# A change to a kernel

A Trainium2 kernel in raw Bass. Each change is traced through the code before it is run; then its result is given, and at the end why.

## The inputs

From the reference program:

~~~python
D_MODEL = 1024
BATCH = 1
SEQ = 512
DEPTH = 1
HEAD_DIM = 64
A_HEADS = 4
A_VDIM = 2 * HEAD_DIM
B_HEADS = 8
B_KV_HEADS = 2
B_WINDOW = 128
C_HEADS = 8
C_KV_HEADS = 2
CMP_BLOCK = 32
CMP_STRIDE = 16
CMP_HIDDEN = 256
SEL_BLOCK = 64
N_SELECT = 16
C_WINDOW = 512
MIX_WIDTH = B_HEADS * HEAD_DIM
N_BRANCH = 3
D_FF = 4 * D_MODEL
NUM_BUCKETS = 32
MAX_DISTANCE = 128
TOTAL_HEADS = A_HEADS + B_HEADS + C_HEADS
Q_BLOCK = 128
SEL_Q_BLOCK = 64
NEG_INF = -1e30
FORCE_BONUS = 1e4
EPS = 1e-6
SPLIT_SIZES = (
    A_HEADS * 2 * HEAD_DIM,
    A_HEADS * 2 * HEAD_DIM,
    A_HEADS * A_VDIM,
    B_HEADS * HEAD_DIM,
    B_KV_HEADS * HEAD_DIM,
    B_KV_HEADS * HEAD_DIM,
    C_HEADS * HEAD_DIM,
    6 * C_KV_HEADS * HEAD_DIM,
    C_HEADS * 3,
    N_BRANCH * D_MODEL,
)
IN_COLS = sum(SPLIT_SIZES)
DEPTH_2 = 2
GRID_W = 64
CTX_LEN = 256
AXIS_DIM = HEAD_DIM // 2
ROPE_THETA = 10000.0
N_MOD = 6
GLA_HEADS = 4
GLA_DK = 64
GLA_DV = 128
GLA_GATE_RANK = 16
GLA_GATE_NORM = 16.0
def setup_inputs(seed=0):
    out = dict(first_inputs(seed))
    for name, value in second_inputs(seed + 1).items():
        if name != "x":
            out[name + "_2"] = value
    return out
def setup_inputs(seed=0):
    import zlib
    import numpy as np
    out = dict(_drawn_inputs(seed))
    spreads = {}
    factors = {'diff_lambda': 8.0,
     'sinks': 8.0,
     'ctx_2': 3.495,
     'mod_b_2': 3.599,
     'norm_mix_2': 8.0,
     'norm_ffn_2': 6.449,
     'gla_gate_b_2': 8.0,
     'gla_out_norm_2': 8.0,
     'att_q_norm_2': 8.0,
     'att_k_norm_2': 8.0,
     'swa_sink_2': 8.0,
     'swa_q_norm_2': 8.0,
     'swa_k_norm_2': 8.0,
     'router_group_b_2': 8.0,
     'router_expert_b_2': 8.0}
    for name, (base, spread) in spreads.items():
        noise = np.random.default_rng([zlib.crc32(name.encode()), seed]).standard_normal(out[name].shape)
        drawn = base * np.exp(spread * noise) if base else spread * noise
        out[name] = __import__('jax').numpy.asarray(drawn.astype(out[name].dtype))
    for name, factor in factors.items():
        out[name] = (out[name] * factor).astype(out[name].dtype)
    return out
~~~

## The kernel

This version passes the check below. Parts that the changes do not touch are left out, as marked.

~~~python
import math
from contextlib import ExitStack
import numpy as np
import concourse.bass as bass
from concourse import mybir
P = 128
D = 1024
KD = D // P
S = 512
CTX = 256
T = S + CTX
HD = 64
# ... lines 13 to 22 left out
RING = 4
# ... lines 24 to 49 left out
        self.sem = nc.alloc_semaphore(name)
        self.base = 0
    def value(self, n):
        return self.base + n
    def advance(self, n):
        self.base += n
# ... lines 56 to 62 left out
class Core:
# ... lines 64 to 69 left out
        self.H = sb("H", [P, KD, T])
        self.ring = sb("ring", [P, RING, 4096])
# ... lines 72 to 94 left out
        self.plan = {name: (c, kt, n) for c, (name, kt, n) in enumerate(self.plan_list)}
# ... lines 96 to 99 left out
        self.lent = 0
# ... lines 101 to 113 left out
    def feed(self, sync, consumed):
        while self.issued < min(consumed + RING - self.lent, len(self.plan_list)):
# ... lines 116 to 120 left out
            sync.dma_start(self.ring[:, c % RING, 0:kt * n], self.dram["weights"][c, :, 0:kt * n])\
                .then_inc(self.w_loaded[c % RING].sem, 16)
# ... lines 123 to 129 left out
    def await_chunk(self, pe, c):
        pe.wait_ge(self.w_loaded[c % RING].sem, 16 * (c // RING + 1))
# ... lines 132 to 135 left out
def dense(core, name, jobs, finish, both=True, beside=None):
# ... lines 137 to 141 left out
    before, after = {}, {}
# ... lines 143 to 153 left out
        core.mods_done = done
    with ExitStack() as stack:
# ... lines 156 to 158 left out
        block = stack.enter_context(nc.Block(name))
        @block.sync
        def _(sp):
            core.feed(sp, used)
        @block.tensor
        def _(pe):
            seen = None
            for n, (chunk, release, rows_n, cols, pairs) in enumerate(jobs):
# ... lines 167 to 174 left out
                last.then_inc(f["products_done"].sem, 1)
# ... lines 176 to 182 left out
        def _(dve):
            def scale(m):
                c, w = core.chunk(f"mod{m}")
                dve.wait_ge(core.w_loaded[c % RING].sem, 16 * (c // RING + 1))
# ... lines 187 to 199 left out
            for n in range(0, len(jobs), lanes):
                for m in before.get(n, ()):
                    scale(m)
                dve.wait_ge(f["products_done"].sem, f["products_done"].value(n + 1))
                finish(dve, n, core.bank(n % banks, jobs[n][2], jobs[n][3])).then_inc(f["evacuated_v"].sem, 1)
        if both or beside is not None:
            @block.scalar
            def _(act):
                for n in range(len(jobs)):
                    if both and n % 2:
                        act.wait_ge(f["products_done"].sem, f["products_done"].value(n + 1))
                        finish(act, n, core.bank(n % banks, jobs[n][2], jobs[n][3])).then_inc(f["evacuated_s"].sem, 1)
                    for m in after.get(n, ()):
                        act.wait_ge(f["mod_summed"].sem, f["mod_summed"].value(m + 1))
                        if m >= 2:
                            stored = f[f"mod_stored{m % 2}"]
                            act.wait_ge(stored.sem, stored.value(16 * (m // 2)))
                        act.activation(rows[:, m % 2, :], core.bank(7, 2), ACT.Copy).then_inc(f["mod_copied"].sem, 1)
        if beside is not None:
            @block.gpsimd
            def _(pool):
                for mods in beside:
                    for m in mods:
                        pool.wait_ge(f["mod_copied"].sem, f["mod_copied"].value(m + 1))
                        pool.dma_start(core.dram["mod_rows"][m // 12, :, 512 * (m % 12):512 * (m % 12) + 512],
                                       rows[:, m % 2, :]).then_inc(f[f"mod_stored{m % 2}"].sem, 16)
                for z in range(2):
                    pool.wait_ge(f[f"mod_stored{z}"].sem, f[f"mod_stored{z}"].value(16 * (core.mods_done // 2)))
# ... lines 228 to 230 left out
    core.consumed = used
# ... lines 232 to 237 left out
def head_normed(core, name, jobs, scratch, dest, gain, group, const, sources=None):
# ... lines 239 to 244 left out
    with nc.Block(name) as block:
        @block.sync
        def _(sp):
            core.feed(sp, used)
        @block.tensor
        def _(pe):
            seen = None
            for n in range(N + 1):
                if n < N and not sources:
# ... lines 254 to 260 left out
                    last.then_inc(f["products_done"].sem, 1)
                if n >= 1:
# ... lines 263 to 265 left out
                    if m >= 2:
                        pe.wait_ge(f["rooted"].sem, f["rooted"].value(m - 1))
# ... lines 268 to 270 left out
        def _(act):
            for n in range(N + 1):
                if n < N:
                    cols = jobs[n][3]
                    if not sources:
                        act.wait_ge(f["products_done"].sem, f["products_done"].value(n + 1))
# ... lines 277 to 280 left out
                if n >= 1:
# ... lines 282 to 289 left out
                    act.activation(r, r, ACT.Exp, scale=-0.5).then_inc(f["rooted"].sem, 1)
        @block.vector
        def _(dve):
            for n in range(N):
                cols = jobs[n][3]
                dve.wait_ge(f["rooted"].sem, f["rooted"].value(n + 1))
                dve.scalar_tensor_tensor(out=dest(n), in0=tile(n), scalar=gain(n),
                                         in1=roots[:, n % 2, 0:cols], op0=ALU.mult, op1=ALU.mult)\
                    .then_inc(f["normed"].sem, 1)
# ... lines 299 to 302 left out
    core.consumed = used
def normalise(core, name, parts, scale, shift=None):
    nc, f = core.nc, core.flags
    with ExitStack() as stack:
# ... lines 307 to 309 left out
        with nc.Block(name) as block:
            @block.sync
            def _(sp):
                core.feed(sp, core.consumed)
            @block.scalar
            def _(act):
                for n in range(N):
# ... lines 317 to 321 left out
                    if k == KD - 1:
# ... lines 323 to 326 left out
                        act.activation(r, r, ACT.Exp, scale=-0.5).then_inc(f["rooted"].sem, 1)
            @block.tensor
            def _(pe):
                for n in range(N):
                    (t0, tn), k = parts[n // KD], n % KD
                    pe.wait_ge(f["squared"].sem, f["squared"].value(n + 1))
                    pe.matmul(core.bank(n // KD, P, tn), core.const("ones"), squares[:, n % 2, 0:tn],
                              start=k == 0, stop=k == KD - 1).then_inc(f["summed"].sem, 1)
            @block.vector
            def _(dve):
                for p, (t0, tn) in enumerate(parts):
                    dve.wait_ge(f["rooted"].sem, f["rooted"].value(p + 1))
                    for k in range(KD):
                        last = dve.scalar_tensor_tensor(out=core.H[:, k, t0:t0 + tn], in0=core.X[:, k, t0:t0 + tn],
                                                        scalar=scale(k, p), in1=roots[:, t0:t0 + tn],
                                                        op0=ALU.mult, op1=ALU.mult)
                    if shift is not None:
                        core.v_chain(dve, last)
                        for k in range(KD):
                            dve.tensor_scalar(core.H[:, k, t0:t0 + tn], core.H[:, k, t0:t0 + tn], shift(k, p),
                                              None, ALU.add)
        for k, v in (("squared", N), ("summed", N), ("rooted", len(parts))):
            f[k].advance(v)
def attention(core, name, units, bias_loads=()):
# ... lines 351 to 367 left out
    with ExitStack() as stack:
# ... lines 369 to 373 left out
        with nc.Block(name) as block:
            @block.sync
            def _(sp):
                if bias_loads:
                    sp.wait_ge(f["tables_stored"].sem, 32)
                for n, (dst, src, after) in enumerate(bias_loads):
                    if after is not None:
                        sp.wait_ge(f["biased"].sem, f["biased"].value(after + 1))
                    sp.dma_start(dst, src).then_inc(f[f"bias_loaded{n % 2}"].sem, 16)
                core.feed(sp, core.consumed)
            @block.tensor
            def _(pe):
                def scores(n):
                    u = units[n]
                    if n >= NS:
                        pe.wait_ge(f["exped"].sem, f["exped"].value(n - NS + 1))
# ... lines 390 to 393 left out
                    last.then_inc(f["scored"].sem, 1)
# ... lines 395 to 426 left out
            def _(dve):
                def soften(n):
                    u = units[n]
                    w = u["width"]
                    dve.wait_ge(f["scored"].sem, f["scored"].value(n + 1))
# ... lines 432 to 448 left out
                def weigh(n):
                    u = units[n]
                    w = u["width"]
                    dve.wait_ge(f["exped"].sem, f["exped"].value(n + 1))
# ... lines 453 to 469 left out
            def _(act):
                for n in range(U + LAG):
                    if n < U:
# ... lines 473 to 476 left out
                        act.activation(probs[:, n % SL, 0:w], row, ACT.Exp, bias=stats[:, n % 4, 0:1],
                                       scale=1.0 if u["bias"] is None else -1.0,
                                       accum_out=stats[:, n % 4, 1:2]).then_inc(f["exped"].sem, 1)
# ... lines 480 to 488 left out
    for k in ("scored", "biased", "exped", "weighted", "attended"):
# ... lines 490 to 511 left out
def plan_weights():
    plan = [(f"proj{i}", KD, 512) for i in range(7)] + [("proj7", KD, 24), ("cmp0", 16, 256), ("cmp1", 16, 256)]
    for n in range(3):
        plan += [(f"mg{n}_0", KD, 512), (f"mg{n}_1", KD, 512), (f"branch{n}", 4, 1024)]
    plan += [(f"out{i}", KD, 512) for i in range(2)]
    for name, kt, n, beside in (("up", KD, 512, MODS_BESIDE_UP), ("down", 32, P, MODS_BESIDE_DOWN)):
        for i in range(8):
            plan += [(f"{name}{i}", kt, n)] + [(f"mod{m}", KD, 512) for m in beside[i]]
    plan += [("ev0", KD, 512), ("ev1", KD, 288), ("ev2", KD, 512), ("ev3", KD, 512), ("ev4", KD, 512)]
    plan += [(f"ev_out{i}", KD, 512) for i in range(2)]
    plan += [("od0", KD, 512), ("od1", KD, 512), ("od2", KD, 256)]
    plan += [(f"od_out{i}", KD, 512) for i in range(2)]
    return plan
def load_inputs(core):
# ... lines 526 to 528 left out
    with nc.Block("load") as block:
        @block.sync
        def _(sp):
            sp.dma_start(core.X[:, :, 0:S], x).then_inc(f["misc_loaded"].sem, 16)
            sp.dma_start(core.con[:, :], dram["con"]).then_inc(f["misc_loaded"].sem, 16)
            core.feed(sp, 0)
        @block.scalar
        def _(act):
            act.dma_start(core.par[:, :], dram["par"]).then_inc(f["misc_loaded"].sem, 16)
            act.dma_start(core.X[:, :, S:T], c).then_inc(f["misc_loaded"].sem, 16)
            act.dma_start(core.router[:, :, :, :], dram["router"]).then_inc(f["misc_loaded"].sem, 16)
            act.wait_ge(f["misc_loaded"].sem, 80)
        @block.vector
        def _(dve):
            dve.memset(core.eps[:, :], EPS)
    f["misc_loaded"].advance(80)
NEG_LAM, SUBLN, AQ_G, BQ_G, CQ_G, ATT_G, SWA_G, N_DERIVED = range(8)
def derive(core):
# ... lines 547 to 550 left out
    with ExitStack() as stack:
# ... lines 552 to 559 left out
        with nc.Block("derive") as block:
            @block.sync
            def _(sp):
                sp.dma_start(onehot[:, :], dram["onehot"]).then_inc(f["misc_loaded"].sem, 16)
                sp.dma_start(rel[:, :], dram["rel"]).then_inc(f["misc_loaded"].sem, 16)
                sp.wait_ge(f["made"].sem, f["made"].value(1))
                for lo, table in ((0, table_ac), (12, table_b)):
                    n = table.shape[0]
                    sp.dma_start(dram["bias"][lo:lo + n], table[:, :].rearrange("h (o t) -> h o t", o=1)
                                 .broadcast_to([n, P, TABLE])).then_inc(f["tables_stored"].sem, 16)
            @block.vector
            def _(dve):
# ... lines 572 to 578 left out
                dve.wait_ge(f["exped"].sem, f["exped"].value(1))
# ... lines 580 to 583 left out
                dve.wait_ge(f["products_done"].sem, f["products_done"].value(1))
# ... lines 585 to 589 left out
                dve.memset(table_b[:, MASKED_FROM:TABLE], NEG).then_inc(f["made"].sem, 1)
            @block.tensor
            def _(pe):
                pe.wait_ge(f["squared"].sem, f["squared"].value(1))
                pe.matmul(core.bank(4, P, 2), core.const("ones"), prod[:, :], start=True, stop=True)\
                    .then_inc(f["summed"].sem, 1)
                pe.wait_ge(f["misc_loaded"].sem, f["misc_loaded"].value(32))
                for b, (lo, hi) in enumerate(((0, 12), (12, 20))):
                    pe.matmul(core.bank(2 * b, hi - lo), rel[:, lo:hi], onehot[:, 0:512], start=True, stop=True)
                    last = pe.matmul(core.bank(2 * b + 1, hi - lo, TABLE - 512), rel[:, lo:hi],
                                     onehot[:, 512:TABLE], start=True, stop=True)
                last.then_inc(f["products_done"].sem, 1)
            @block.scalar
            def _(act):
                act.wait_ge(f["summed"].sem, f["summed"].value(1))
                act.activation(exps[:, :], core.bank(4, P, 2), ACT.Exp).then_inc(f["exped"].sem, 1)
                act.activation(sig[:, :], par("c"), ACT.Sigmoid).then_inc(f["silued"].sem, 1)
    f["misc_loaded"].advance(32)
    for k in ("squared", "exped", "silued", "products_done", "summed", "made"):
        f[k].advance(1)
def modulation(core):
    nc, f = core.nc, core.flags
    with nc.sbuf_tensor("mod_row_tiles", [96, 2, P], F32) as R, nc.Block("modulation") as block:
        @block.sync
        def _(sp):
            for l in range(2):
                sp.dma_start(R[:, l, :], core.dram["mod_rows"][l].rearrange("v (m p) -> (v m) p", p=P))\
                    .then_inc(f["misc_loaded"].sem, 16)
        @block.tensor
        def _(pe):
            pe.wait_ge(f["misc_loaded"].sem, f["misc_loaded"].value(32))
            for l in range(2):
                last = pe.transpose(core.bank(0, P, 96, P * l), R[:, l, :], core.const("ident", 96)[:, 0:96])
            last.then_inc(f["turned"].sem, 1)
        @block.vector
        def _(dve):
            dve.wait_ge(f["turned"].sem, f["turned"].value(1))
            for l in range(2):
                for v in range(2):
                    dve.tensor_tensor(core.mods[:, l, :, v], core.bank(0, P, 48, P * l + 48 * v),
                                      core.param("mod_b", 48 * l, 48), ALU.add)
    f["misc_loaded"].advance(32)
    f["turned"].advance(1)
    with nc.Block("mod_gains") as block:
        @block.vector
        def _(dve):
            for l in range(2):
                for which, name in ((1, "norm_mix_2"), (4, "norm_ffn_2")):
                    for v in range(2):
                        dve.scalar_tensor_tensor(
                            out=core.mod_gain[:, l, which // 4, :, v], in0=core.mods[:, l, 8 * which:8 * which + 8, v],
                            scalar=1.0, in1=core.param(name, 8 * l, 8), op0=ALU.add, op1=ALU.mult)
# ... lines 642 to 645 left out
def residual(core, name, chunks, src, parts, gate=None, beside=None):
    jobs, where = [], []
# ... lines 648 to 661 left out
    dense(core, name, jobs, finish, both=False, beside=beside)
def feature_jobs(core, cname, parts, tiles=None, release=True):
    c, w = core.chunk(cname)
    tiles = range(w.shape[2] // P) if tiles is None else tiles
    jobs = []
    for j in tiles:
        for p, (t0, tn) in enumerate(parts):
            jobs.append((c, release and j == tiles[-1] and p == len(parts) - 1, P, tn,
                         [(w[:, k, j * P:(j + 1) * P], core.H[:, k, t0:t0 + tn]) for k in range(KD)]))
    return jobs
def token_jobs(core, cname, tokens, lo, hi, release=True):
    c, w = core.chunk(cname)
    return [(c, release and t == tokens - 1, P, hi - lo,
             [(core.H[:, k, t * P:(t + 1) * P], w[:, k, lo:hi]) for k in range(KD)]) for t in range(tokens)]
def compress(core, CK, KC, VC, CG, CG0):
    nc, f, dram = core.nc, core.flags, core.dram
    N2 = 2 * NC_CMP
    with ExitStack() as stack:
# ... lines 680 to 688 left out
        for kv in range(2):
            core.used_up[core.plan[f"cmp{kv}"][0]] = (f["products_done"], f["products_done"].value(kv + 1))
        with nc.Block("compress") as block:
# ... lines 692 to 704 left out
            def _(dve):
                dve.wait_ge(f["misc_loaded"].sem, f["misc_loaded"].value(128))
                for kv in range(2):
# ... lines 708 to 712 left out
                    last.then_inc(f["made"].sem, 1)
                dve.wait_ge(f["products_done"].sem, f["products_done"].value(2))
# ... lines 715 to 718 left out
                dve.wait_ge(f["exped"].sem, f["exped"].value(1))
                core.v_chain(dve, dve.tensor_scalar(t[:, :], t[:, :], 1.0, 0.5, ALU.add, ALU.mult))
                dve.tensor_tensor(x[:, :], t[:, :], x[:, :], ALU.mult).then_inc(f["made"].sem, 1)
                dve.wait_ge(f["summed"].sem, f["summed"].value(1))
                dve.tensor_copy(VC[:, :], core.bank(2, NC_CMP, P))
                dve.wait_ge(f["rooted"].sem, f["rooted"].value(1))
# ... lines 725 to 731 left out
            def _(pe):
                for kv in range(2):
                    c, w = core.chunk(f"cmp{kv}")
                    core.await_chunk(pe, c)
                    pe.wait_ge(f["made"].sem, f["made"].value(kv + 1))
# ... lines 737 to 739 left out
                    last.then_inc(f["products_done"].sem, 1)
                pe.wait_ge(f["made"].sem, f["made"].value(3))
# ... lines 742 to 751 left out
            def _(act):
                act.activation(CG[:, :, :], CG[:, :, :], ACT.Sigmoid).then_inc(f["silued"].sem, 1)
                act.wait_ge(f["squared"].sem, f["squared"].value(1))
                act.activation(t[:, :], t[:, :], ACT.Tanh, scale=math.sqrt(2 / math.pi)).then_inc(f["exped"].sem, 1)
                act.wait_ge(f["summed"].sem, f["summed"].value(1))
                act.activation(sq[:, :], core.bank(1, P, N2), ACT.Square).then_inc(f["normed"].sem, 1)
                act.wait_ge(f["turned"].sem, f["turned"].value(1))
                core.s_chain(act, act.activation(root[:, :], core.bank(3, P, N2), ACT.Ln, bias=core.eps[:, 0:1],
                                                 scale=1.0 / HD))
                act.activation(root[:, :], root[:, :], ACT.Exp, scale=-0.5).then_inc(f["rooted"].sem, 1)
    core.consumed += 2
    f["misc_loaded"].advance(128)
    f["made"].advance(3)
    f["products_done"].advance(2)
    for k in ("squared", "exped", "summed", "rooted", "silued", "normed", "turned"):
# ... lines 767 to 770 left out
def first_block(core):
    nc, f = core.nc, core.flags
    normalise(core, "norm1", [LAT], lambda k, p: core.param("norm_mix", k, 1))
    with ExitStack() as stack:
# ... lines 775 to 785 left out
        with ExitStack() as inner:
            def tmp(name, shape):
                return inner.enter_context(nc.sbuf_tensor(name, shape, F32))
            CK = tmp("CK", [P, 2, S])
# ... lines 790 to 802 left out
            to = [CK[:, 0, :], CK[:, 1, :]]
            jobs += token_jobs(core, "proj5", 4, P, 512)
            to += [V[:, t, 512:896] for t in range(4)]
            jobs += token_jobs(core, "proj6", 4, 0, 512)
            to += [V[:, t, 0:512] for t in range(4)]
            jobs += token_jobs(core, "proj7", 4, 0, 24)
            to += [CG[:, t, :] for t in range(4)]
            dense(core, "project_v", jobs, copy_out(core, lambda n: to[n]))
# ... lines 811 to 858 left out
        with ExitStack() as inner:
            def tmp(name, shape):
                return inner.enter_context(nc.sbuf_tensor(name, shape, F32))
            scratch = tmp("squares2", [P, 2, 512]), tmp("roots2", [P, 2, 512])
# ... lines 863 to 869 left out
        jobs = [j for i in range(8) for j in feature_jobs(core, f"up{i}", [LAT])]
# ... lines 871 to 879 left out
def branches(core, Q, YS):
    nc, f = core.nc, core.flags
    with nc.sbuf_tensor("gates", [P, 2, S], F32) as SG, nc.sbuf_tensor("gated_y", [P, 2, S], F32) as GY:
        for n in range(3):
            for half in range(2):
                core.used_up[core.plan[f"mg{n}_{half}"][0]] = \
                    (f["products_done"], f["products_done"].value(8 * n + 4 * half + 4))
            core.used_up[core.plan[f"branch{n}"][0]] = (f["down_done"], f["down_done"].value(8 * n + 8))
        with nc.Block("branches") as block:
            @block.sync
            def _(sp):
                core.feed(sp, core.consumed + 9)
            @block.tensor
            def _(pe):
                for i in range(24):
# ... lines 895 to 900 left out
                    last = products(pe, core.bank(i % 2), [(w[:, k, (m % 4) * P:(m % 4 + 1) * P], core.H[:, k, 0:S])
                                                           for k in range(KD)])
                    last.then_inc(f["products_done"].sem, 1)
# ... lines 904 to 912 left out
            def _(act):
                for i in range(24):
                    act.wait_ge(f["products_done"].sem, f["products_done"].value(i + 1))
                    if i >= 2:
                        act.wait_ge(f["gated"].sem, f["gated"].value(i - 1))
                    act.activation(SG[:, i % 2, :], core.bank(i % 2), ACT.Sigmoid).then_inc(f["silued"].sem, 1)
# ... lines 919 to 931 left out
    for k in ("products_done", "down_done", "silued", "gated"):
        f[k].advance(24)
def rotate(core, name, tiles, cos_sin):
    nc, f = core.nc, core.flags
    with nc.sbuf_tensor(name + "_turned", [P, 2, S], F32) as R, nc.Block(name) as block:
        @block.tensor
        def _(pe):
            for n, tile in enumerate(tiles):
                if n >= 2:
                    pe.wait_ge(f["normed"].sem, f["normed"].value(n - 1))
                pe.matmul(core.bank(n % 2), core.const("rot"), tile, start=True, stop=True)\
                    .then_inc(f["turned"].sem, 1)
        @block.vector
        def _(dve):
            for n, tile in enumerate(tiles):
                dve.wait_ge(f["turned"].sem, f["turned"].value(n + 1))
                dve.tensor_tensor(R[:, n % 2, :], core.bank(n % 2), cos_sin[:, 1, :], ALU.mult)
                core.v_chain(dve, dve.tensor_tensor(tile, tile, cos_sin[:, 0, :], ALU.mult))
                dve.tensor_tensor(tile, tile, R[:, n % 2, :], ALU.add).then_inc(f["normed"].sem, 1)
# ... lines 951 to 954 left out
def gla_decays(core, z, GQ, GK, LR, gate_w, bufs, rates):
    nc, f = core.nc, core.flags
    CLIP = 40.0
    NCH = T // P
    B, G, EQ, EK0, EK1, QB, KE = (b[:, :] for b in bufs)
    GQf, GKf = (x[:, :, :].rearrange("p a t -> p (a t)") for x in (GQ, GK))
# ... lines 961 to 963 left out
    class Decays:
        @staticmethod
        def tensor(pe):
            for a in range(2):
                for p, (t0, tn) in enumerate(parts):
                    pe.matmul(core.bank(4 + 2 * a + p, P, tn), gate_w[:, z, a * P:(a + 1) * P], LR[:, t0:t0 + tn],
                              start=True, stop=True).then_inc(f["scored"].sem, 1)
        @staticmethod
        def vector(dve):
            def step(ins):
# ... lines 974 to 986 stand in the diff
            for c in range(2 * NCH):
                last = dve.tensor_tensor_scan(out=by_chunk(B)[:, c, :], data0=by_chunk(KE)[:, c, :],
                                              data1=by_chunk(G)[:, c, :], initial=0.0, op0=ALU.mult, op1=ALU.add)
            step(last)
            if z == 1:
                step(dve.tensor_tensor(G, G, B, ALU.subtract))
                step(dve.tensor_copy(rates[:, 0:1, :].rearrange("p a c -> p c a"), by_chunk(B)[:, :, P - 1:P]))
                step(dve.tensor_tensor(by_chunk(B), by_chunk(G),
                                       over(rates[:, 0:1, :].rearrange("p a c -> p c a"), P), ALU.add))
            end = P - 1 if z == 0 else 0
            total = by_chunk(B)[:, :, end:end + 1]
            step(dve.tensor_copy(rates[:, 1:2, :].rearrange("p a c -> p c a"), total))
            total = rates[:, 1:2, :].rearrange("p a c -> p c a")
            for half in range(2):
                mid = by_chunk(B)[:, :, 64 * half + 32:64 * half + 33]
                EK = (EK0, EK1)[half]
                step(dve.tensor_copy(rates[:, 2 + half:3 + half, :].rearrange("p a c -> p c a"), mid))
                mid = rates[:, 2 + half:3 + half, :].rearrange("p a c -> p c a")
                dve.tensor_tensor(by_chunk(EK), over(mid, P), by_chunk(B), ALU.subtract)
                t = slice(64 * half, 64 * half + 64)
                step(dve.tensor_tensor(by_chunk(EQ)[:, :, t], by_chunk(B)[:, :, t], over(mid, 64), ALU.subtract))
                step(dve.tensor_scalar(EK, EK, CLIP, None, ALU.min))
            step(dve.tensor_scalar(EQ, EQ, CLIP, None, ALU.min))
# ... lines 1010 to 1049 stand in the diff
        @block.sync
        def _(sp):
# ... lines 1052 to 1082 stand in the diff
    NCH = T // P
    order = [4, 5, 0, 1, 2, 3] if z == 0 else [5, 4, 3, 2, 1, 0]
    mask = core.const("causal_st") if z == 0 else core.const("anti_st")
    steps = [(n, c, h) for n, c in enumerate(order) for h in range(4)]
    with nc.Block(f"gla{z}") as block:
        @block.tensor
        def _(pe):
            def scores(i):
                n, c, h = steps[i]
                a, rows = h // 2, slice(64 * (h % 2), 64 * (h % 2) + 64)
# ... lines 1093 to 1097 left out
                last.then_inc(f["scored"].sem, 1)
# ... lines 1099 to 1104 left out
            def values(i):
                n, c, h = steps[i]
                a, rows = h // 2, slice(64 * (h % 2), 64 * (h % 2) + 64)
                v = GV[:, c, h * P:(h + 1) * P]
# ... lines 1109 to 1111 left out
                last = pe.matmul(core.bank(4 + i % 2, P, P), v, att[:, i % 2, :], start=True, stop=n == 0)
                if n:
                    pe.wait_ge(f["added"].sem, f["added"].value(i - 3))
                    last = pe.matmul(core.bank(4 + i % 2, P, P), state[rows, h, :], QB[rows, a, c * P:(c + 1) * P],
# ... lines 1116 to 1120 left out
                pe.matmul(core.bank(6 + i % 2, P, P), keys[:, (i // 2) % 2, :], v, start=True, stop=True)\
# ... lines 1122 to 1128 left out
        def _(act):
            for j in range(len(steps) // 2):
                act.wait_ge(f["turned"].sem, f["turned"].value(j + 1))
                if j >= 2:
                    act.wait_ge(f["summed"].sem, f["summed"].value(2 * j - 2))
                act.activation(keys[:, j % 2, :], core.bank(2 + j % 2, P, P), ACT.Copy).then_inc(f["copied"].sem, 1)
        @block.vector
        def _(dve):
            def masked(i):
                dve.wait_ge(f["scored"].sem, f["scored"].value(i + 1))
                if i >= 2:
                    dve.wait_ge(f["attended"].sem, f["attended"].value(i - 1))
                dve.tensor_tensor(att[:, i % 2, :], mask, core.bank(i % 2, P, P), ALU.mult)\
                    .then_inc(f["weighted"].sem, 1)
            def out(i):
# ... lines 1144 to 1146 left out
                dst, ps = GO[:, h, c * P:(c + 1) * P], core.bank(4 + i % 2, P, P)
# ... lines 1148 to 1154 left out
                if n == 0:
                    last = dve.tensor_copy(state[rows, h, :], u)
                else:
                    last = dve.scalar_tensor_tensor(out=state[rows, h, :], in0=state[rows, h, :],
                                                    scalar=rates[rows, 1, a * NCH + c:a * NCH + c + 1], in1=u,
# ... lines 1160 to 1167 left out
    for k in ("scored", "weighted", "attended", "summed", "emptied", "added"):
# ... lines 1169 to 1171 left out
def even_layer(core):
# ... lines 1173 to 1175 left out
    with ExitStack() as stack:
        def sb(name, shape):
            return stack.enter_context(nc.sbuf_tensor(name, shape, F32))
        AQ = sb("eAQ", [P, 4, T])
        LR = sb("LR", [32, T])
        gate_w = sb("gate_w", [32, 2, 256])
        with ExitStack() as inner:
            def tmp(name, shape):
                return inner.enter_context(nc.sbuf_tensor(name, shape, F32))
            AK = tmp("eAK", [P, T])
            AV = tmp("eAV", [P, T // P, P])
            trig = tmp("trig", [P, 2, S])
            with nc.Block("load_trig") as block:
                @block.sync
                def _(sp):
                    sp.dma_start(trig[:, :, :], dram["trig"]).then_inc(f["misc_loaded"].sem, 16)
                    sp.dma_start(gate_w[:, :, :], dram["gate_w"]).then_inc(f["misc_loaded"].sem, 16)
                    sp.wait_ge(f["misc_loaded"].sem, f["misc_loaded"].value(32))
            f["misc_loaded"].advance(32)
            scratch = tmp("squares_e", [P, 2, 512]), tmp("roots_e", [P, 2, 512])
            jobs = feature_jobs(core, "ev0", parts)
            jobs += feature_jobs(core, "ev1", parts, tiles=range(1), release=False)
            dests = [AQ[:, j, t0:t0 + tn] for j in range(4) for t0, tn in parts] + [AK[:, t0:t0 + tn] for t0, tn in parts]
            head_normed(core, "project_eqk", jobs, scratch, lambda n: dests[n],
                        lambda n: core.derived[:, ATT_G:ATT_G + 1] if n < 8 else core.param("att_k"), HD,
                        core.const("blocks"))
            c, w = core.chunk("ev1")
            jobs = [(c, False, 32, tn, [(w[:, k, 256:288], core.H[:, k, t0:t0 + tn]) for k in range(KD)])
                    for t0, tn in parts]
            jobs += token_jobs(core, "ev1", T // P, P, 2 * P)
            to = [LR[:, t0:t0 + tn] for t0, tn in parts] + [AV[:, t, :] for t in range(T // P)]
            dense(core, "project_ev", jobs, copy_out(core, lambda n: to[n]))
            rotate(core, "rope_e", [AQ[:, j, 0:S] for j in range(4)] + [AK[:, 0:S]], trig)
            units = []
            for h in range(8):
                j, g = h % 4, h // 4
                rows = slice(64 * g, 64 * g + 64)
                for t0, tn, keys in ((0, S, [(0, S), (S, CTX)]), (S, CTX, [(S, CTX)])):
                    tiles = [t for k0, kn in keys for t in range(k0 // P, (k0 + kn) // P)]
                    for i in range(tn // P):
                        last = i == tn // P - 1
                        units.append(unit(
                            AQ[rows, j, t0 + i * P:t0 + (i + 1) * P], [AK[rows, k0:k0 + kn] for k0, kn in keys],
                            [AV[:, t, :] for t in tiles], (0 if t0 == 0 else 1), i * P,
                            evac=(AQ[rows, j, t0:t0 + tn], (64 * g, 64 * g + 64)) if last else None))
            attention(core, "attn_e", plan_outputs(units))
        GQ, GK = sb("GQ", [P, 2, T]), sb("GK", [P, 2, T])
        GR = sb("GR", [P, 4, T])
        GV = sb("GV", [P, T // P, 512])
        jobs = feature_jobs(core, "ev2", parts)
        to = [x[:, a, t0:t0 + tn] for x in (GQ, GK) for a in range(2) for t0, tn in parts]
        def take_qk(eng, n, ps):
            scale = HD ** -0.5 if n < 4 else 1.0
# ... lines 1229 to 1256 stand in the diff
                return inner.enter_context(nc.sbuf_tensor(name, shape, F32))
            scratch = core.H[:, 0:2, 0:512], core.H[:, 2:4, 0:512]
            tiles = [GO[:, h, t0:t0 + tn] for h in range(4) for t0, tn in parts]
            head_normed(core, "norm_g", [(None, False, P, t.shape[-1], None) for t in tiles], scratch,
                        lambda n: tiles[n], lambda n: core.param("gla_norm"), P, core.const("ones"), sources=tiles)
            with nc.Block("silu_r") as block:
                @block.scalar
                def _(act):
                    for h in range(4):
                        act.activation(core.H[:, h, :], GR[:, h, :], ACT.Sigmoid).then_inc(f["silued"].sem, 1)
                @block.vector
                def _(dve):
                    for h in range(4):
                        core.v_chain(dve, dve.tensor_tensor(GO[:, h, :], GO[:, h, :], GR[:, h, :], ALU.mult))
                        dve.wait_ge(f["silued"].sem, f["silued"].value(h + 1))
                        dve.tensor_tensor(GO[:, h, :], GO[:, h, :], core.H[:, h, :], ALU.mult)
            f["silued"].advance(4)
        residual(core, "even_out", ["ev_out0", "ev_out1"],
                 lambda k, t0, tn: (GO if k < 4 else AQ)[:, k % 4, t0:t0 + tn], parts,
                 gate=lambda m, p: core.mods[:, 0, 16 + m, p:p + 1])
def odd_layer(core):
# ... lines 1278 to 1280 left out
    with ExitStack() as stack:
# ... lines 1282 to 1284 left out
        K = sb("oK", [P, T])
        V = sb("oV", [P, T // P, P])
        trig = sb("trig_o", [P, 2, S])
        masks = sb("masks_o", [P, 640 + 512])
        with nc.Block("load_trig_o") as block:
            @block.sync
            def _(sp):
                sp.dma_start(trig[:, :, :], dram["trig"]).then_inc(f["misc_loaded"].sem, 16)
                sp.dma_start(masks[:, :], dram["window"]).then_inc(f["misc_loaded"].sem, 16)
                sp.wait_ge(f["misc_loaded"].sem, f["misc_loaded"].value(32))
# ... lines 1295 to 1303 left out
        dense(core, "project_ov", token_jobs(core, "od2", T // P, P, 2 * P), copy_out(core, lambda n: V[:, n, :]))
        rotate(core, "rope_o", [Q[:, j, :] for j in range(8)] + [K[:, 0:S]], trig)
        units = []
        for h in range(16):
            j, g = h % 8, h // 8
            rows = slice(64 * g, 64 * g + 64)
            for i in range(4):
# ... lines 1311 to 1313 left out
                units.append(unit(
                    Q[rows, j, i * P:(i + 1) * P], [K[rows, S:T], *split_keys(K, rows, lo, hi)],
# ... lines 1316 to 1326 left out
def route(core, l, tokens, weight, posu, tile_slot, tile_ready, expert_end, load_first):
    nc, f, dram = core.nc, core.flags, core.dram
    NT = tokens // P
    TILES = expert_tiles(tokens)
    with ExitStack() as stack:
# ... lines 1332 to 1344 left out
        before = sb("rt_before", [P, NT + 1, 16])
        count = sb("rt_count", [P, NT, 16])
# ... lines 1347 to 1356 left out
        with nc.Block(f"route{l}") as block:
            @block.tensor
            def _(pe):
                for t in range(NT):
                    last = products(pe, core.bank(0, P, 20, 20 * t),
                                    [(core.H[:, k, t * P:(t + 1) * P], core.router[:, l, k, :]) for k in range(KD)])
                last.then_inc(f["products_done"].sem, 1)
                for t in range(NT):
                    if t >= 2:
                        pe.wait_ge(f["copied"].sem, f["copied"].value(t - 1))
                    for k in range(KD):
                        last = pe.transpose(core.bank(4 + 2 * (t % 2) + k // 4, P, P, P * (k % 4)),
                                            core.H[:, k, t * P:(t + 1) * P], core.const("ident"))
                    last.then_inc(f["rows_turned"].sem, 1)
                pe.wait_ge(f["made"].sem, f["made"].value(2))
# ... lines 1372 to 1377 left out
            def _(dve):
# ... lines 1379 to 1388 left out
                dve.memset(no_token[:, :], 0).then_inc(f["made"].sem, 1)
# ... lines 1390 to 1392 left out
                dve.wait_ge(f["products_done"].sem, f["products_done"].value(1))
# ... lines 1394 to 1408 left out
                dve.wait_ge(f["exped"].sem, f["exped"].value(1))
# ... lines 1410 to 1423 left out
                dve.tensor_tensor(both[:, :, :], first[:, :, :], second[:, :, :], ALU.add).then_inc(f["made"].sem, 1)
# ... lines 1425 to 1428 left out
                step(dve.tensor_copy(count[:, :, :], core.bank(2, P, 16 * NT).rearrange("p (t e) -> p t e", e=16)))
                for t in range(NT):
                    step(dve.tensor_tensor(before[:, t + 1, :], before[:, t, :], count[:, t, :], ALU.add))
# ... lines 1432 to 1448 left out
                dve.tensor_copy(posu[:, :, :], pos[:, :, :]).then_inc(f["made"].sem, 1)
# ... lines 1450 to 1461 left out
                dve.tensor_copy(expert_end[:, :], ends[0:1, 0, :]).then_inc(f["made"].sem, 1)
                dve.wait_ge(f["exped"].sem, f["exped"].value(2))
# ... lines 1464 to 1468 left out
            def _(act):
                for t in range(NT):
                    if t == 2:
                        act.wait_ge(f["weighted"].sem, f["weighted"].value(1))
                        act.activation(tmp4[:, :, :], tmp4[:, :, :], ACT.Exp).then_inc(f["exped"].sem, 1)
# ... lines 1474 to 1479 left out
                act.activation(one[:, :, 6:7], one[:, :, 6:7], ACT.Exp).then_inc(f["exped"].sem, 1)
            @block.sync
            def _(sp):
                sp.wait_ge(f["made"].sem, f["made"].value(1))
# ... lines 1484 to 1493 left out
            def _(pool):
                pool.wait_ge(f["stored"].sem, f["stored"].value(16))
                pool.wait_ge(f["made"].sem, f["made"].value(3))
                for z in range(2):
                    for t in range(NT):
                        pool.indirect_dma_start(dram["slot_token"][0:TILES * P, :],
                                                bass.IndirectOffsetOnAxis(ap=posu[:, z, t:t + 1], axis=0),
                                                token[:, t:t + 1], None).then_inc(f["scattered"].sem, 16)
                pool.wait_ge(f["scattered"].sem, f["scattered"].value(32 * NT))
    for k, n in (("products_done", 1), ("made", 4), ("turned", 1), ("weighted", 2), ("exped", 2), ("stored", 16),
# ... lines 1504 to 1506 left out
def experts(core, l, parts):
    nc, f, dram = core.nc, core.flags, core.dram
    tokens = sum(tn for _, tn in parts)
    NT = tokens // P
# ... lines 1511 to 1518 left out
    with ExitStack() as stack:
# ... lines 1520 to 1539 left out
        with ExitStack() as inner:
# ... lines 1541 to 1547 left out
            h_flat = core.H[:, :, :].rearrange("p k t -> p (k t)")
            HT = [h_flat[:, n * D:(n + 1) * D] for n in range(U)]
            Y = [h_flat[:, (U + n) * D:(U + n + 1) * D] for n in range(U)]
            with nc.Block(f"experts{l}") as block:
# ... lines 1552 to 1750 left out
        for name, count in (("gu_loaded", N_EXP), ("dn_loaded", N_EXP), ("idx_loaded", TILES), ("gathered", TILES),
                            ("y_stored", TILES)):
            for u in range(U):
                f[f"{name}{u}"].advance(16 * ((count - u + U - 1) // U))
        combine_pairs(core, l, parts, weight, posu, GU)
def combine_pairs(core, l, parts, weight, posu, space):
    nc, f, dram = core.nc, core.flags, core.dram
    tokens = sum(tn for _, tn in parts)
    NT = tokens // P
# ... lines 1760 to 1762 left out
    with nc.Block(f"combine{l}") as block:
        @block.gpsimd
        def _(pool):
            for t in range(NT):
                if t >= 2:
                    pool.wait_ge(f["made"].sem, f["made"].value(t - 1))
                for z in range(2):
                    pool.indirect_dma_start(YP[:, t % 2, z, :], None, dram["y_rows"][0:TILES * P, :],
                                            bass.IndirectOffsetOnAxis(ap=posu[:, z, t:t + 1], axis=0))\
                        .then_inc(f[f"pair{t % 2}{z}"].sem, 16)
        @block.tensor
        def _(pe):
            for t in range(NT):
                pe.wait_ge(f["made"].sem, f["made"].value(t + 1))
                if t >= 2:
                    pe.wait_ge(f["added"].sem, f["added"].value(t - 1))
                for k in range(KD):
                    last = pe.transpose(core.bank(2 * (t % 2) + k // 4, P, P, P * (k % 4)), YS[:, t % 2, k * P:(k + 1) * P],
                                        core.const("ident"))
                last.then_inc(f["turned"].sem, 1)
        @block.vector
        def _(dve):
            def weighted_sum(t):
# ... lines 1786 to 1791 left out
                dve.scalar_tensor_tensor(out=YS[:, t % 2, :], in0=YP[:, t % 2, 1, :], scalar=weight[:, 1, t:t + 1],
                                         in1=YS[:, t % 2, :], op0=ALU.mult, op1=ALU.add).then_inc(f["made"].sem, 1)
# ... lines 1794 to 1805 left out
    for name in ("made", "turned", "added"):
# ... lines 1807 to 1810 left out
def store(core):
    nc, f, dram = core.nc, core.flags, core.dram
    with nc.Block("store") as block:
        @block.sync
        def _(sp):
            sp.dma_start(dram["outT"].rearrange("(k p) t -> p k t", p=P), core.X[:, :, 0:S]).then_inc(f["out_stored"].sem, 16)
            sp.wait_ge(f["out_stored"].sem, 16)
def build_program(nc, dram, stages=99):
    with ExitStack() as ctx:
        core = Core(nc, ctx, dram)
# ... lines 1821 to 1834 left out
def shape_constants():
# ... lines 1836 to 1852 left out
    con["token_no"] = s + P * np.arange(T // P)[None, :]
# ... lines 1854 to 1864 left out
    ang = np.tile(np.repeat(ang[:, :, None, :], 2, 2).reshape(S, HD).T, (2, 1))
# ... lines 1866 to 1871 left out
def pairs(w, heads, axis):
    order = np.arange(heads).reshape(2, heads // 2).T.reshape(-1)
# ... lines 1874 to 1876 left out
def laid_out(a):
# ... lines 1878 to 1893 left out
    src = {"proj0": aq, "proj1": ak, "proj2": pairs(bq, 8, 1), "proj3": pairs(cq, 8, 1),
# ... lines 1895 to 1897 left out
           "ev3": gr, "ev4": gv, "od0": odq[:, 0:512], "od1": odq[:, 512:1024], "od2": od[:, 1024:1280]}
# ... lines 1899 to 1919 left out
    plan = plan_weights()
# ... lines 1921 to 1946 left out
    gate_w = np.zeros((32, 2, 256), np.float32)
# ... lines 1948 to 1976 left out
~~~

## The check

Each version is built for the chip and then run in the instruction-level simulator with its race detector on. The run must end, and the outputs must be finite and agree with the reference within bounds. A version can fail by a data race, a semaphore race, a deadlock, NaN or inf, wrong values, a read of memory that it has not written, or a refusal by the build. The simulator fills memory that was never written with NaN and refuses most reads of bytes that still belong to an earlier tile. The race detector takes semaphore waits and drains, with what follows from them, as order. Queue order serves between TensorE's matmuls and transposes, except in the row-tile case below; on another engine it does not order a compute instruction's write after an earlier compute instruction's read, whatever the distance. It also counts as data races, when nothing orders them, two engines on one PSUM bank and 32-partition quadrant, reads included; two matmuls from different row tiles of one tiling mode into one bank and quadrant; and two Pool instructions in which different Q7 cores both read or both write the same 16 partitions, the cores being counted from each operand's start partition. A wait on an engine's compute instruction covers its earlier compute instructions. Most reads of SBUF or PSUM bytes last written under another tensor's name are refused, padding included.

## Change 1, to the kernel above

~~~diff
--- before.py
+++ after.py
@@ -974,13 +974,13 @@
                 core.v_chain(dve, ins)
             for a in range(2):
                 for p, (t0, tn) in enumerate(parts):
-                    dve.wait_ge(f["scored"].sem, f["scored"].value(2 * a + p + 1))
+                    dve.wait_ge(f["scored"].sem, f["scored"].value(4 * z + 2 * a + p + 1))
                     last = dve.tensor_scalar(G[:, a * T + t0:a * T + t0 + tn], core.bank(4 + 2 * a + p, P, tn),
                                              core.param("gla_b", 2 * z + a, 1), None, ALU.add)
             step(last)
             dve.scalar_tensor_tensor(out=B, in0=G, scalar=-1.0, in1=G, op0=ALU.mult, op1=ALU.max)\
                 .then_inc(f["made"].sem, 1)
-            dve.wait_ge(f["rooted"].sem, f["rooted"].value(1))
+            dve.wait_ge(f["rooted"].sem, f["rooted"].value(z + 1))
             step(dve.scalar_tensor_tensor(out=G, in0=G, scalar=0.0, in1=B, op0=ALU.min, op1=ALU.subtract))
             step(dve.tensor_scalar(G, G, 1.0 / 16.0, None, ALU.mult))
             step(dve.memset(KE, 1.0))
@@ -1010,40 +1010,21 @@
             step(dve.tensor_tensor(by_chunk(KE), over(total, P), by_chunk(B), ALU.subtract))
             dve.tensor_copy(QB, B).then_inc(f["made"].sem, 1)
             for n, (e, x) in enumerate(((EQ, GQf), (QB, GQf), (EK0, GKf), (EK1, GKf), (KE, GKf))):
-                dve.wait_ge(f["exped"].sem, f["exped"].value(n + 1))
+                dve.wait_ge(f["exped"].sem, f["exped"].value(5 * z + n + 1))
                 dve.tensor_tensor(e, e, x, ALU.mult)
         @staticmethod
         def scalar_softplus(act):
-            act.wait_ge(f["made"].sem, f["made"].value(1))
+            act.wait_ge(f["made"].sem, f["made"].value(2 * z + 1))
             core.s_chain(act, act.activation(B, B, ACT.Exp, scale=-1.0))
             act.activation(B, B, ACT.Ln, bias=1.0).then_inc(f["rooted"].sem, 1)
         @staticmethod
         def scalar_exps(act):
-            act.wait_ge(f["made"].sem, f["made"].value(2))
+            act.wait_ge(f["made"].sem, f["made"].value(2 * z + 2))
             for e in (EQ, QB, EK0, EK1, KE):
                 act.activation(e, e, ACT.Exp).then_inc(f["exped"].sem, 1)
             act.activation(rates[:, 1, :], rates[:, 1, :], ACT.Exp)
-        @staticmethod
-        def advance():
-            f["scored"].advance(4)
-            f["made"].advance(2)
-            f["rooted"].advance(1)
-            f["exped"].advance(5)
     return Decays
-def run_decays(core, z, decays):
-    with core.nc.Block(f"decays{z}") as block:
-        @block.tensor
-        def _(pe):
-            decays.tensor(pe)
-        @block.vector
-        def _(dve):
-            decays.vector(dve)
-        @block.scalar
-        def _(act):
-            decays.scalar_softplus(act)
-            decays.scalar_exps(act)
-    decays.advance()
-def project_beside_decays(core, jobs, to, decays):
+def project_beside_decays(core, jobs, to, forward, backward):
     nc, f = core.nc, core.flags
     used = core.use_up(jobs)
     with nc.Block("project_gr_gv") as block:
@@ -1052,31 +1033,41 @@
             core.feed(sp, used - 2)
         @block.tensor
         def _(pe):
-            decays.tensor(pe)
+            forward.tensor(pe)
             seen = None
             for n, (chunk, release, rows, cols, pairs) in enumerate(jobs):
                 if chunk != seen:
                     core.await_chunk(pe, chunk)
                     seen = chunk
+                if n == 8:
+                    pe.wait_ge(f["made"].sem, f["made"].value(1))
+                    backward.tensor(pe)
                 if n >= 4:
                     pe.wait_ge(f["evacuated_s"].sem, f["evacuated_s"].value(n - 3))
                 products(pe, core.bank(n % 4, rows, cols), pairs).then_inc(f["products_done"].sem, 1)
         @block.vector
         def _(dve):
-            decays.vector(dve)
+            forward.vector(dve)
+            dve.wait_ge(f["products_done"].sem, f["products_done"].value(8))
+            backward.vector(dve)
         @block.scalar
         def _(act):
             for n, job in enumerate(jobs):
                 act.wait_ge(f["products_done"].sem, f["products_done"].value(n + 1))
                 act.activation(to[n], core.bank(n % 4, job[2], job[3]), ACT.Copy).then_inc(f["evacuated_s"].sem, 1)
                 if n == 1:
-                    decays.scalar_softplus(act)
+                    forward.scalar_softplus(act)
+                if n == 5:
+                    forward.scalar_exps(act)
                 if n == 8:
-                    decays.scalar_exps(act)
+                    backward.scalar_softplus(act)
+                if n == 11:
+                    backward.scalar_exps(act)
     f["products_done"].advance(len(jobs))
     f["evacuated_s"].advance(len(jobs))
     core.consumed = used
-    decays.advance()
+    for name, count in (("scored", 8), ("made", 4), ("rooted", 2), ("exped", 10)):
+        f[name].advance(count)
 def gla_chunks(core, z, GV, GO, bufs, rates, state, keys, att):
     nc, f = core.nc, core.flags
     _, _, EQ, EK0, EK1, QB, KE = (b[:, :].rearrange("p (a t) -> p a t", a=2) for b in bufs)
@@ -1229,28 +1220,31 @@
             if eng is nc.scalar:
                 return eng.activation(to[n], ps, ACT.Copy, scale=scale)
             return eng.tensor_scalar(to[n], ps, scale, None, ALU.mult)
-        core.lent = 1
+        core.lent = 2
         dense(core, "project_gqk", jobs, take_qk)
         GO = sb("GO", [P, 4, T])
         with ExitStack() as inner:
             def tmp(name, shape):
                 return inner.enter_context(nc.sbuf_tensor(name, shape, F32))
             n = 2 * T
-            lent = core.ring[:, core.plan["ev_out1"][0] % RING, :]
-            folded = [tmp(name, [P, n]) for name in ("gEQ", "gEK0", "gEK1")] + [lent[:, 0:n], lent[:, n:2 * n]]
+            first_lent, spent = core.plan["ev_out0"][0] % RING, core.plan["ev3"][0] % RING
+            assert first_lent < RING - 1
+            lent = core.ring[:, first_lent:first_lent + 2, :].rearrange("p s n -> p (s n)")
+            lent = [lent[:, i * n:(i + 1) * n] for i in range(5)]
+            folded = [[tmp(name, [P, n]) for name in ("gEQ", "gEK0", "gEK1")] + lent[0:2],
+                      lent[2:5] + [core.ring[:, spent, 0:n], core.ring[:, spent, n:2 * n]]]
             go_flat = GO[:, :, :].rearrange("p h t -> p (h t)")
-            h_flat = core.H[:, :, :].rearrange("p k t -> p (k t)")
-            bufs = [[flat[:, 0:n], flat[:, n:2 * n]] + folded for flat in (go_flat, h_flat)]
-            rates = tmp("rates", [P, 4, 2 * T // P])
+            bufs = [[go_flat[:, 0:n], go_flat[:, n:2 * n]] + folded[z] for z in range(2)]
+            rates = [tmp(f"rates{z}", [P, 4, 2 * T // P]) for z in range(2)]
             state = tmp("state", [P, 4, P])
             keys = tmp("keys", [P, 2, P])
             att = tmp("att", [P, 2, P])
             jobs = feature_jobs(core, "ev3", parts) + token_jobs(core, "ev4", T // P, 0, 512)
             to = [GR[:, a, t0:t0 + tn] for a in range(4) for t0, tn in parts] + [GV[:, t, :] for t in range(T // P)]
-            project_beside_decays(core, jobs, to, gla_decays(core, 0, GQ, GK, LR, gate_w, bufs[0], rates))
-            gla_chunks(core, 0, GV, GO, bufs[0], rates, state, keys, att)
-            run_decays(core, 1, gla_decays(core, 1, GQ, GK, LR, gate_w, bufs[1], rates))
-            gla_chunks(core, 1, GV, GO, bufs[1], rates, state, keys, att)
+            project_beside_decays(core, jobs, to, *(gla_decays(core, z, GQ, GK, LR, gate_w, bufs[z], rates[z])
+                                                    for z in range(2)))
+            for z in range(2):
+                gla_chunks(core, z, GV, GO, bufs[z], rates[z], state, keys, att)
             core.lent = 0
         with ExitStack() as inner:
             def tmp(name, shape):
~~~

### Trace

1. The diff, hunk by hunk.
   - `gla_decays` waits: `scored`, `rooted`, `made` and `exped` targets gain an offset by z. `advance()` and `run_decays` go away.
   - `project_beside_decays` takes `forward` and `backward`. PE issues the backward gate matmuls (banks 4 to 7) at n == 8. DVE runs both passes, with a `products_done` 8 wait between. ACT places softplus and exps at n = 1, 5, 8, 11. The advances become 8, 4, 2, 10.
   - `even_layer`: `core.lent` goes from 1 to 2. Buffers for z = 1 leave `core.H` for `GO` and ring slots. The buffers kept in the ring took one lent slot and now take two lent slots and the ev3 slot. `rates` becomes two tensors.

2. Semaphore values. Forward gives `scored` 1..4, `made` 1..2, `rooted` 1, `exped` 1..5. Backward waits `scored` 4+2a+p+1 = 5..8, `made` 3 and 4, `rooted` 2, `exped` 6..10. Each semaphore has one incrementing engine (PE, DVE, ACT, ACT). The advances of 8, 4, 2, 10 equal the totals, so the counts agree.

3. Can the three engines block each other? PE does forward gates, then jobs 0 to 3. ACT evacuates jobs 0 and 1, then waits `made` 1, which DVE gives after `scored` 4. ACT at n = 5 waits `made` 2, which DVE gives after `rooted` 1. DVE finishes forward on `exped` 5, then waits `products_done` 8. PE reaches n = 7 on `evacuated_s` 4, already given before the n = 5 exps. At n = 8 PE waits `made` 1, long since given, and issues `scored` 5..8. ACT at n = 8 needs `products_done` 9, for which PE needs `evacuated_s` 5. Backward softplus then needs `made` 3, which DVE gives after `products_done` 8 and `scored` 8. The exps at n = 11 need `made` 4, given after `rooted` 2. No cycle.

4. PSUM. Do the backward matmuls hit banks 4 to 7 while DVE still reads the forward values? The forward reads come before `step(last)` and the instruction that increments `made` to 1, and PE waits for that. A wait on an engine's compute instruction covers its earlier compute instructions. Jobs use banks 0 to 3. This closes.

5. Reuse of B and G. Both passes use `go_flat`. The last forward reads of B precede the `made` 2 increment, ACT waits on that, and DVE then waits `exped` 5 before the backward writes. G's forward reads by the scans end before chained steps. `GO` receives outputs only in the later `gla_chunks` block, which does not use B or G (`_, _, EQ, ...`). The chunks of z = 0 therefore do not spoil the z = 1 factors.

6. Spent slot. Backward QB and KE are in the slot of ev3. The ev3 jobs are 4 tiles by 2 parts, n = 0..7, and DVE waits `products_done` 8 before backward starts. PE's reads of ev3 are over. What is issued into that slot next is od0, four chunks later, which is limited by `lent`. This closes.

7. Shapes. n = 2T = 1536. Two slots give 8192 columns, and five buffers need 7680. The third runs over columns 3072 to 4608, across the slot boundary, contiguous in the partition. The ev3 slot holds 2n = 3072 of 4096. ScalarE and VectorE accept SBUF fp32 operands here. `rates` grows by 4 * 12 * 4 = 192 bytes per partition.

8. Which chunks own the lent slots? The plan puts ev0, ev1, ev2, ev3, ev4, ev_out0, ev_out1 in succession. Let ev0 be chunk e. With RING = 4, ev_out0 is e+5 and shares a slot with ev1 (e+1). ev_out1 is e+6 and shares a slot with ev2 (e+2). If the mod chunks number 24, e = 61 and `first_lent` = 66 % 4 = 2, so the assert holds.

9. When is each of those loaded? `feed` issues while `self.issued < min(consumed + RING - self.lent, ...)`. In `project_eqk`, ev0 is released and ev1 is not: used = e+1, bound e+5, so chunks up to ev4 (e+4) are issued. In `project_ev`, `token_jobs(core, "ev1", T // P, P, 2 * P)` has release true by default: used = e+2. `core.lent` is still 0 there, as the only printed assignments are 0 at construction, this one, and 0 at the end. The bound is e+6, so chunk e+5, which is ev_out0, is issued into ev1's slot. `attention` feeds with the same consumed count.

10. Does `core.lent = 2` come in time? It stands before `project_gqk`, after `project_ev` and `attn_e`. In `project_gqk` used = e+3, bound e+3+4-2 = e+5, while issued is already e+6. Nothing is taken back. With the old value 1 the bound was e+6, which kept exactly ev_out1 out, and ev_out0 could sit in its own slot untouched. Now ev_out0's slot is lent while its load has already been issued.

11. What writes into that slot? `lent[0:2]` are forward QB and KE, columns 0 to 3072 of ev_out0's slot. `step(dve.memset(KE, 1.0))` writes columns 1536 to 3072, and `dve.tensor_copy(QB, B)` writes columns 0 to 1536. Backward EQ takes the remainder from 3072. The load writes `ring[:, c % RING, 0:kt * n]`, 8 * 512 = 4096 columns, so it covers all of these bytes.

12. Is there an order between that DMA and the memset? The load's completion is on `w_loaded[slot]`. The printed waits on it are for a chunk's own use: PE's `await_chunk` and the DVE `scale` for mods. ev1's wait asks for 16 * ((e+1)//4 + 1), one round lower than ev_out0's count. The first wait for ev_out0 is in `even_out`, after the writes. SP waiting or a block ending does not stand for the data having landed: the Trainium skill's DMA page says the ordering an author has is the completion semaphore reaching its full count. So the DMA write and the DVE writes are unordered on every schedule. The deciding builder detail, whether a block's end drains DMAs, is not printed, and the explicit DMA waits in `load` and `load_trig` suggest it does not.

13. If the load happens to land first, the values are still lost. `residual(core, "even_out", ["ev_out0", ...])` awaits the count already reached and reads decay factors as weights, because `feed` never issues ev_out0 again. The numbers would be finite and wrong, behind the race.

14. Weighing. Handshakes, banks, shapes and the spent slot hold. The late `lent` lets ev_out0's load share bytes with QB and KE, without a wait: an unordered write pair, certain to exist in the program. Wrong values from the overwritten weights stand second. The forecast is a data race.

Verdict before the run: it fails with a data race (chance of passing: 4 in 100).

### Result

The version failed with a data race.

~~~text
RaceCondition: Single-core race (core 0)
WRITE(ring) without proper synchronization with prior op WRITE(ring) that updates w_loaded2 to 272, but this WRITE only waited on w_loaded2 >= 256. The prior op is SDMA packets on HWDGE queue of SP (qSPDynamicHW) engines 0,1,2,3,4,5,6,7,8,9,10,11,12,13,14,15 (#104 on engine 0).
Prior Instruction I-7577 :  SP DMACopy wait:S[products_done]>=126 out=[dt.float32@ring_set+8192:[[16384, 128], [1, 4096]]] in=[dt.float32@in_weights_set+34603008:[[4096, 128], [1, 4096]]] queue=qSPDynamicHW mode=Copy oob_is_err=True cce_op=AluOpType.bypass single_packet=False ant_dge_precooked=True  update:S[w_loaded2]+=16
Current Instruction I-9503 : DVE Memset wait:S[v_step]>=455 out=[dt.float32@ring_set+9728:[[16384, 128], [1, 1536]]] mode=Const constant=1065353216  update:S[v_step]++1
~~~

## Trying a fix

Steps 9 to 12 found it. I-7577 is ev_out0's load, chunk 66, into slot 2, raising `w_loaded2` to 272; I-9503 is the `KE` memset at 9728. The reservation must precede `project_ev`, the first feed that reaches chunk 66; no other printed feed needs mending.

~~~diff
--- before.py
+++ after.py
@@ -1196,4 +1196,5 @@
             jobs += token_jobs(core, "ev1", T // P, P, 2 * P)
             to = [LR[:, t0:t0 + tn] for t0, tn in parts] + [AV[:, t, :] for t in range(T // P)]
+            core.lent = 2
             dense(core, "project_ev", jobs, copy_out(core, lambda n: to[n]))
             rotate(core, "rope_e", [AQ[:, j, 0:S] for j in range(4)] + [AK[:, 0:S]], trig)
@@ -1221,5 +1222,4 @@
                 return eng.activation(to[n], ps, ACT.Copy, scale=scale)
             return eng.tensor_scalar(to[n], ps, scale, None, ALU.mult)
-        core.lent = 2
         dense(core, "project_gqk", jobs, take_qk)
         GO = sb("GO", [P, 4, T])
~~~

With `ev0` as e, bounds are e+4 in `project_ev` and `attn_e`, then e+5 in `project_gqk` and beside the decays. `ev4` is already issued, so nothing starves, and `ev_out0` waits until `lent` returns to 0 before `norm_g`. The risks are a left-out feed inside `gla_chunks`, or a second race in the overlapped passes; the counts and buffer handoffs appear closed, so a pass is likely. Chance of passing: 88 in 100.

The patched version passed the check.

The run confirms that moving `core.lent = 2` before `project_ev` cures the race, and the feared feed inside `gla_chunks` or second race did not show; the patched version was not run on a chip. No order is added to the passes. What is given up is the early load of `ev_out0` during `project_ev`, which the loan rules out anyway. Both lent slots and the overlapped passes stay. The bounds in the try rest on left-out lines of `use_up` and `feed`; the pass agrees with them.

## Why change 1 failed

A slot may be lent only if the feed has not yet issued the load that fills it next: unless they are ordered after that load's completion the lent buffers' writes race with it, and even then they overwrite weights that `feed` does not send again. Before the change only ev_out1's slot was lent, and the bound e+6 in `project_gqk` still kept that load out.

A chip would be harmed too (not run). Even if the load lands early, QB and KE overwrite weights that `feed` does not send again.

The trace in hindsight. The forecast before the first run was right. Steps 9 to 12 decided it, and they hold.

Step 8 made e = 61 depend on 24 mod chunks, and step 9 depended on the left-out `use_up` and `feed` lines. The chunk and slot in the message settle step 8. The message does not name the block that issued the load, but the pass with the loan declared just before `project_ev` bears out step 9. Step 12 left open whether a block's end drains DMAs; the message shows that no such order covered this load. Step 13's second fault, overwritten ev_out0 weights, was not reached by the run. The patched version does not have it, since ev_out0 is loaded after the loan ends.

To carry over. When a change lends one more slot of a prefetch ring, compute the feed bound at every earlier call and check that the slot's next load has not already been issued before the loan is declared.
